# A change to a kernel

A Trainium2 kernel in raw Bass. Each change is traced through the code before it is run; then its result is given, and at the end why.

## The inputs

From the reference program:

~~~python
D_MODEL = 2048
BATCH = 1
SEQ = 256
DEPTH = 1
N_MEM = 256
D_MIX = 2 * D_MODEL
D_SSD = D_MIX // 2
D_SC = D_MIX - D_SSD
SSD_HEADDIM = 64
SSD_HEADS = D_SSD // SSD_HEADDIM
SSD_GROUPS = 4
SSD_STATE = 128
SSD_CONV = 4
SSD_CHUNK = 256
D_XBC = D_SSD + 2 * SSD_GROUPS * SSD_STATE
DT_MIN = 1e-3
DT_MAX = 1e-1
SC_CONV = 3
SC_GROUPS = 16
XA_HEADS = 4
XA_HEADDIM = 128
D_XA = XA_HEADS * XA_HEADDIM
D_FF = ((8 * D_MODEL + 3 * 256 - 1) // (3 * 256)) * 256
NORM_EPS = 1e-5
D_IN_PROJ = D_SSD + D_XBC + SSD_HEADS + 3 * D_SC
IN_SPLITS = [D_SSD,
             D_SSD + D_XBC,
             D_SSD + D_XBC + SSD_HEADS,
             D_SSD + D_XBC + SSD_HEADS + D_SC,
             D_SSD + D_XBC + SSD_HEADS + 2 * D_SC]
D_MIX_2 = D_MODEL
D_POOL = D_MIX_2 // 4
D_HYENA = 3 * D_MIX_2 // 8
D_GMLP = D_MIX_2 - D_POOL - D_HYENA
POOL_WINDOWS = (2, 4, 8, 16)
N_POOL_GROUPS = len(POOL_WINDOWS)
POOL_GROUP_DIM = D_POOL // N_POOL_GROUPS
HYENA_GROUP_DIM = 128
CHUNK = 128
def setup_inputs(seed=0):
    out = dict(first_inputs(seed))
    for name, value in second_inputs(seed + 1).items():
        if name != "x":
            out[name + "_2"] = value
    return out
def setup_inputs(seed=0):
    import zlib
    import numpy as np
    out = dict(_drawn_inputs(seed))
    spreads = {}
    factors = {'ssd_conv_b': 3.171,
     'd_skip': 6.956,
     'ssd_norm': 4.543,
     'sc_norm': 4.616,
     'mem_norm': 8.0,
     'norm_xa': 8.0,
     'norm_ffn': 4.46,
     'pool_b_2': 6.734,
     'hy_short_b_2': 8.0,
     'hy_filt_freq1_2': 8.0,
     'hy_filt_freq2_2': 23.059,
     'gm_ln_g_2': 3.082,
     'gm_ln_b_2': 8.0,
     'ffn_conv_b_2': 5.179,
     'norm_ffn_2': 3.046}
    for name, (base, spread) in spreads.items():
        noise = np.random.default_rng([zlib.crc32(name.encode()), seed]).standard_normal(out[name].shape)
        drawn = base * np.exp(spread * noise) if base else spread * noise
        out[name] = __import__('jax').numpy.asarray(drawn.astype(out[name].dtype))
    for name, factor in factors.items():
        out[name] = (out[name] * factor).astype(out[name].dtype)
    return out
~~~

## The kernel

This version passes the check below. Parts that the changes do not touch are left out, as marked.

~~~python
import concourse.bass as bass
from concourse import mybir
F32 = mybir.dt.float32
F32R = mybir.dt.float32r
ALU = mybir.AluOpType
ACT = mybir.ActivationFunctionType
AX = mybir.AxisListType
D = 2048
FT = 44
UN = 1024
NRAW = 4
NW = 4
AHEAD = 3
SC = 128.0 ** -0.5
PARAMS = [
    ("norm_mix", 16), ("conv_w", 96), ("conv_b", 24), ("ssd_norm", 16), ("d_skip", 16),
    ("sc_w", 48), ("sc_norm", 16), ("mem_norm", 16), ("norm_xa", 16), ("norm_ffn", 16),
    ("norm_final", 16), ("norm_mix_2", 16), ("pool_b", 4), ("pool_scale", 4), ("hy_w", 54),
    ("hy_b", 18), ("hy_skip", 6), ("norm_ffn_2", 16), ("fc_w", 264), ("fc_b", 88),
    ("norm_final_2", 16), ("dt_bias", 1), ("a_log", 1), ("f_b1", 1), ("f_fr1", 1), ("f_b2", 1),
    ("f_fr2", 1), ("rcnt", 64),
]
POFF = {}
# ... lines 24 to 27 left out
NPAR = _o
MAP = {}
_o = 0
for _n, _c in [("hT", 4096), ("X1", 8192), ("XG", 8192), ("raw", NRAW * UN), ("wh", NW * UN), ("wl", NW * UN),
               ("par", NPAR), ("ident", 128), ("ones", 128), ("gg", 16), ("T", 13 * 256), ("R", 6 * 264), ("RS", 512),
               ("A", 13824)]:
    MAP[_n] = _o
    _o += (_c + 7) // 8 * 8
NWORDS = _o
class Col:
    def __init__(self, n, kind, i, src, c, groups, X, w, kn, ph, first):
        self.n, self.kind, self.i, self.src, self.c = n, kind, i, src, c
        self.groups, self.X, self.w, self.kn, self.ph = groups, X, w, kn, ph
        self.first, self.last = first, first + len(groups) - 1
class Waits:
    def __init__(self, e):
        self.e, self.passed = e, {}
    def wait_ge(self, sem, n):
        if self.passed.get(id(sem), 0) < n:
            self.e.wait_ge(sem, n)
            self.passed[id(sem)] = n
EVAC = ("k", "u", "c", "b", "bc", "xs", "z", "q", "gate", "up", "hv", "hx1", "gv", "hx0", "pool", "gu")
CONV = {"c": 3, "bc": 4, "xs": 4, "hv": 3, "hx1": 3, "hx0": 3, "gate2": 3, "up2": 3}
def columns():
    cols, units = [], []
    def add(kind, i, src, c, groups, X, ph, w=256, kn=4):
        col = Col(len(cols), kind, i, src, c, list(groups), X, w, kn, ph, len(units))
        cols.append(col)
        units.extend((col, g) for g in col.groups)
# ... lines 57 to 109 left out
COLS, UNITS = columns()
NU = len(UNITS)
def of(kind):
    return [c for c in COLS if c.kind == kind]
def convs(col):
    return CONV.get(col.kind + "2" if col.kind in ("gate", "up") and col.ph == 4 else col.kind, 0)
# ... lines 116 to 131 left out
        for what, has in (("EV", c.kind in EVAC or c.kind == "r" or (c.kind == "rn" and c.ph == 3)), ("R", convs(c)),
                          ("S", c.kind in ("c", "b", "bc", "xs", "gate", "up", "hx1", "gv", "pool", "gu") or (c.kind == "rn" and c.i))):
# ... lines 134 to 141 left out
EVN, CVN, RTN, RDN, PREV = tables()
U_MEM = of("v")[-1].last
U_OSC = [[c for c in COLS if c.src == "w_osc"][7].last, [c for c in COLS if c.src == "w_osc"][-1].last]
U_OSSD = [c for c in COLS if c.src == "w_ossd"][-1].last
U_X1 = [max(c.last for c in COLS if c.X == "1" and c.ph == ph) for ph in range(5)]
U_O = [c for c in COLS if c.src == "w_o"][-1].last
U_DOWN = [[c for c in COLS if c.src == w] for w in ("w_down", "w_down_2")]
U_OUT2 = [c for c in COLS if c.src == "w_out_2"][-1].last
SSD0 = {}
def slot_reader(f, kt):
    if kt < 16:
        return U_O if f == 0 else U_OUT2
    return [c for c in U_DOWN[f] if c.groups[0] * 4 <= kt - 16 < c.groups[-1] * 4 + 4][-1].last
def schedule():
    at = {}
    def put(s, piece, i):
        at.setdefault(s, []).append((piece, i))
# ... lines 159 to 301 left out
                put(b + 6, "zk", 2 * hf + 1)
                for i in range(3):
                    put(b + 7 + i, "zim", 3 * hf + i)
                    put(b + 8 + i, "zi", 3 * hf + i)
                b += 11
        if c.kind == "gv":
            put(e + 2, "vgelu", c)
        if c.kind == "gv" and c.i == 2:
            b = e + 3
            for n in range(4):
                put(b + n, "vtm", n)
                put(b + n + 1, "vt", n)
            b += 5
            for st in range(2):
                for n in range(4):
                    put(b + st + n, "ln%d" % n, st)
            for n in range(6):
                put(b + 9 + n, "gmm", n)
                put(b + 10 + n, "gm", n)
        if c.kind == "pool":
            if c.i == 0:
                for n in range(3):
                    put(c.first + (4, 6, 7)[n], "hout", n)
            for i in range(2):
                put(e + 2 + i, "pool0", 2 * c.i + i)
                put(e + 4 + i, "pool1", 2 * c.i + i)
                put(e + 5 + i, "pool2", 2 * c.i + i)
        if c.kind == "gu":
            put(e + 2, "ugelu", c)
            put(e + 3, "umul", c)
    put(NU + 5, "store", 0)
    return at
PLAN = schedule()
STEPS = sorted(PLAN)
LASTSTEP = STEPS[-1]
def program(nc, T_):
    guards = []
    def sem(name):
        g = nc.semaphore(name)
        guards.append(g)
        return g.__enter__()
    BASE = (nc.sbuf_base + 31) // 32 * 32
    slab = nc.sbuf_tensor("slab", [128, NWORDS + 8], F32)
    slab.__enter__()
    def at(name, words, dt=F32, base=None):
        return nc.alloc_sbuf_tensor_at(name, [128, words], dt, offset=4 * MAP[base or name] + BASE)
    hT = at("hT", 4096)
    X1 = at("X1", 8192, F32R)
    XG = at("XG", 8192, F32R)
    Gf = at("Gf", 8192, F32, base="XG")
    raw = at("raw", NRAW * UN)
    wh = at("wh", NW * UN, F32R)
    wl = at("wl", NW * UN, F32R)
    par = at("par", NPAR)
    ident = at("ident", 128)
    ones = at("ones", 128)
    gg = at("gg", 16)
    Tt = at("T", 13 * 256)
    Rt = at("R", 6 * 264)
    RS = at("RS", 512)
    A = at("A", 13824)
    pguards = [nc.psum_tensor(f"ps{i}", [128, 512], F32) for i in range(8)]
    banks = [g.__enter__() for g in pguards]
    d_raw = [sem(f"d_raw{i}") for i in range(NRAW)]
    d_mem = [sem(f"d_mem{i}") for i in range(4)]
    d_x = [sem(f"d_x{i}") for i in range(4)]
    d_par, d_ident, d_mask, d_f1, d_f2, d_b2 = (sem("d_" + n) for n in ("par", "ident", "mask", "f1", "f2", "b2"))
    d_out = [sem(f"d_out{i}") for i in range(4)]
    hi, lo, mm = sem("hi"), sem("lo"), sem("mm")
    evA, evD, evS, cvA, cvV = (sem(n) for n in ("evA", "evD", "evS", "cvA", "cvV"))
    rA, rD, rP = sem("rA"), sem("rD"), sem("rP")
    mh, ml, x1h, x1l = sem("mh"), sem("ml"), sem("x1h"), sem("x1l")
    bsh, bsl, yh, yl, oh, ol, ph, pl, poh, pol, hoh, hol, guh, gul = (sem(n) for n in (
        "bsh", "bsl", "yh", "yl", "oh", "ol", "ph", "pl", "poh", "pol", "hoh", "hol", "guh", "gul"))
    sq, acc, fold, nmm, nsq, nv = (sem(n) for n in ("sq", "acc", "fold", "nmm", "nsq", "nv"))
    sq2, acc2, fold2, nmm2, fA, fv, hA, hP, og = (sem(n) for n in ("sq2", "acc2", "fold2", "nmm2", "fA", "fv", "hA", "hP", "og"))
    s_ones, s_pad, s_gg, mtP, memc_s, vc = (sem(n) for n in ("ones", "pad", "gg", "mtP", "memc", "vc"))
    cG, bG, bsq, gn, brA, br = (sem(n) for n in ("cG", "bG", "bsq", "gn", "brA", "br"))
    dtA, dtV, dtP, xbc, cb, cbv, zs = (sem(n) for n in ("dtA", "dtV", "dtP", "xbc", "cb", "cbv", "zs"))
    sT, sB, sx, sR, sE, sMg, sMv, sY, s4, s5, sS, s6 = (sem(n) for n in (
        "sT", "sB", "sx", "sR", "sE", "sMg", "sMv", "sY", "s4", "s5", "sS", "s6"))
    snm, snA, snv, yv = (sem(n) for n in ("snm", "snA", "snv", "yv"))
    qk, sm, dv, ex, pt, ptc, pv = (sem(n) for n in ("qk", "sm", "dv", "ex", "pt", "ptc", "pv"))
    gs, pr = sem("gs"), sem("pr")
    fP, fV, fl = sem("fP"), sem("fV"), sem("fl")
    zm, zP, zA, zfP, zfA, zkV, zkG, ziP, ziV, hoV = (sem(n) for n in (
        "zm", "zP", "zA", "zfP", "zfA", "zkV", "zkG", "ziP", "ziV", "hoV"))
    vg_s, vP, vA, lnV, lnA, lnG, gP, gV, ug, um = (sem(n) for n in (
        "vg", "vP", "vA", "lnV", "lnA", "lnG", "gP", "gV", "ug", "um"))
    s_cones, pV, pP, p2V, outV, outP = (sem(n) for n in ("cones", "pV", "pP", "p2V", "outV", "outP"))
    def P(name, i=0, p=128):
        return par[0:p, POFF[name] + i:POFF[name] + i + 1]
    def a_(off, n, p=128):
        return A[0:p, off:off + n]
    def tile(i, n=1):
        return Tt[:, 256 * i:256 * (i + n)]
    def EVb(c, i=0, n=1):
        return tile(2 * (c.n % 2) + i, n)
    def Sb(c, i=0, n=1):
        return tile(4 + 2 * (c.n % 2) + i, n)
    def Rb(c, i):
        k = 2 * (c.n % 2) + i
        return Rt[:, 264 * k:264 * k + 264]
    def bank(c, i):
        return banks[2 * (c.n % 2) + i]
    def hk(k, n=1):
        return hT[:, k * 256:(k + n) * 256]
    def Xhi(X, k):
        return X[:, k * 512:k * 512 + 256]
    def Xlo(X, k):
        return X[:, k * 512 + 256:k * 512 + 512]
    def rsb(ni):
        i = (ni + 1) % 2
        return RS[:, 256 * i:256 * i + 256]
    memT = a_(2048, 4096)
    memc = a_(6144, 2)
    kT = lambda i: a_(256 * i, 256)
    vv = lambda mt: a_(1024 + 512 * mt, 512)
    Uo, Co, Vo = ([a_(o + 256 * i, 256) for i in range(2)] for o in (12288, 12800, 13312))
    V2 = a_(13312, 512)
    gsq, gv_, gu_, gy_ = (a_(2048 + 512 * i, 512) for i in range(4))
    XS = lambda j: a_(2048 + 256 * (j % 8), 256)
    ZS = lambda j: a_(4096 + 256 * (j % 8), 256)
    BT = lambda g: a_(6144 + 256 * g, 256)
    CT = lambda g: a_(7168 + 256 * g, 256)
    cbm = lambda g: a_(8192 + 384 * g, 384)
    mask = a_(9728, 384)
    dtb = [a_(10112 + 256 * i, 256, 32) for i in range(8)]
    acs = dtb[7]
    dcol = a_(12160, 128)
    Dd = lambda q: a_((10112, 12288)[q], 768)
    Mm = lambda q: a_((10880, 13056)[q], 768)
    xdt = lambda q: a_((11648, 6144)[q], 256)
    sacc = lambda g: tile(8 + g % 2)
    srs = lambda g: Rt[:, 264 * (4 + g % 2) + 3:264 * (4 + g % 2) + 259]
    vT = tile(12)
    qT = lambda hd: a_(2048 + 256 * hd, 256)
    Pp = lambda hd: a_(3072 + 512 * hd, 512)
    PT = lambda hd: a_(5120 + 512 * hd, 512)
    st_ = lambda hd, st, i: a_(7168 + 16 * hd + 8 * st + i, 1)
    K5 = a_(0, 3840).rearrange("p (m c) -> p m c", m=5)
    Fm, IF = a_(3840, 1024), a_(4864, 1024)
    dec, w3, hf = a_(5888, 1536), a_(7424, 1536), a_(8960, 3072)
    feat, w1, w2 = a_(12032, 256, 33), a_(12288, 64, 33), a_(12352, 64, 64)
    fz, fk_, fz2 = (a_(12416 + 256 * i, 256, 64) for i in range(3))
    zT = lambda e_: a_(5888 + 256 * e_, 256)
    x0 = lambda e_: a_(7424 + 256 * e_, 256)
    vg = lambda e_: a_(8960 + 256 * e_, 256)
    ws, bs, wp = a_(10496, 768), a_(11264, 768), a_(12032, 512)
    ce, cones = a_(12544, 280), a_(12832, 256)
    gain2, zt, zf, vt = Gf[:, 0:1536], Gf[:, 2048:3584], Gf[:, 5120:6656].rearrange("p (m c) -> p m c", m=4), Gf[:, 6656:8192]
    zta, ztb, ztc = (Gf[:, 3584 + 384 * i:3584 + 384 * i + 384] for i in range(3))
    def norm_of(c):
        return 0 if c.kind == "k" else c.ph + 1
    def ev_done(c):
        if c.kind == "r":
            return rP, RTN[c.n]
        if c.kind == "rn":
            return (acc2, c.i) if c.i < 7 else (nmm2, 1)
        return evD, EVN[c.n]
    def s_done(c):
        n = 2 * c.i + 2
        if c.kind == "rn":
            return (acc, 7 * c.ph + 7 + c.i) if c.i < 7 else (nmm, c.ph + 2)
        return {"c": (cG, n), "b": (bG, n), "bc": (xbc, n), "xs": (xbc, n + 8), "gate": (pr, n), "up": (pl, n),
                "hx1": (zm, n), "gv": (vg_s, n), "pool": (pV, 7 * n), "gu": (gul, n)}[c.kind]
    def xtile(c, k):
        if c.X == "M":
            return XG, k, ml, k + 1
        if c.X == "1":
            return X1, k, x1l, 16 * c.ph + k + 1
        if c.X == "S":
            return XG, k, bsl, k + 1
# ... lines 475 to 481 left out
    def ev_out(c, i):
        if c.kind == "k":
            return kT(2 * c.i + i)
        if c.kind == "u":
            return Uo[i]
        if c.kind == "z":
            return ZS(2 * c.i + i)
        if c.kind == "q":
            return qT(2 * c.i + i)
        if c.kind != "c" and convs(c):
            return Rb(c, i)[:, 3:259]
        return Sb(c, i)
    def conv_out(c, i):
        if c.kind == "c":
            return Co[i]
        if c.kind == "hv":
            return zT(2 * c.i + i)
        if c.kind == "hx0":
            return x0(2 * c.i + i)
        return Sb(c, i)
    def conv_of(c, i):
        n = 2 * c.i + i
        return {"c": (1, "sc_w", 16, n, None), "bc": (0, "conv_w", 24, 16 + n, "conv_b"), "xs": (0, "conv_w", 24, n, "conv_b"),
                "hv": (2, "hy_w", 18, 12 + n, "hy_b"), "hx1": (2, "hy_w", 18, 6 + n, "hy_b"), "hx0": (2, "hy_w", 18, n, "hy_b"),
                "gate": (2, "fc_w", 88, n - 44, "fc_b"), "up": (2, "fc_w", 88, n, "fc_b")}[c.kind]
    def norm_gain(ph, k):
        if ph == 3:
            return gg[:, k:k + 1]
        return P({1: "norm_xa", 2: "norm_ffn", 4: "norm_ffn_2"}[ph], k)
    def sq_of(ni, p, c):
        if p == 0:
            return tile(10 if ni == 1 else 8, 2)
        return tile(4 + 2 * (p % 2), 2) if ni < 2 else Sb(c, 0, 2)
    RN = {c.ph + 1: [d for d in COLS if d.kind == "rn" and d.ph == c.ph] for c in of("rn")}
    MEAN = 1.0 / D
    EPS = [1e-5, 1e-5, 1e-5, 1e-5, 1e-5, 1e-6, 1e-6]
    def sync(e):
        w = Waits(e)
        def load(u):
            col, g = UNITS[u]
            r = u % NRAW
            if u >= NRAW:
                w.wait_ge(lo, u - NRAW + 1)
            e.dma_start(raw[:, r * UN:(r + 1) * UN], T_[col.src][col.c, g]).then_inc(d_raw[r], 16)
        for j in range(4):
            e.dma_start(memT[:, j * 1024:(j + 1) * 1024], T_["memT"][:, j * 1024:(j + 1) * 1024]).then_inc(d_mem[j], 16)
            load(j)
            if j == 0:
                e.dma_start(par[:, :], T_["par"]).then_inc(d_par, 16)
        e.dma_start(ident[:, :], T_["ident"]).then_inc(d_ident, 16)
        e.dma_start(mask, T_["mask"]).then_inc(d_mask, 16)
        for s in STEPS:
            for piece, i in PLAN[s]:
                if piece == "split":
                    if i + NRAW < NU:
                        load(i + NRAW)
                    if i < 4:
                        e.dma_start(hT[:, i * 1024:(i + 1) * 1024], T_["xT"][:, i * 1024:(i + 1) * 1024]).then_inc(d_x[i], 16)
                if piece == "fload":
                    w.wait_ge(ol, 4)
                    w.wait_ge(mm, U_O + 1)
                    for dst, name in ((feat, "feat"), (w1, "f_w1"), (w2, "f_w2"), (w3[0:64, :], "f_w3")):
                        e.dma_start(dst, T_[name]).then_inc(d_f1, 16)
                    for dst, name in ((Fm, "dftF"), (dec, "decay")):
                        e.dma_start(dst, T_[name]).then_inc(d_f2, 16)
                if piece == "bload":
                    w.wait_ge(fl, 12)
                    w.wait_ge(fV, 29)
                    w.wait_ge(mm, U_DOWN[0][-1].last + 1)
                    for dst, name in ((IF, "dftI"), (ws, "gm_ws"), (bs, "gm_bs"), (wp, "pool_w"), (gain2, "gm_gb")):
                        e.dma_start(dst, T_[name]).then_inc(d_b2, 16)
        for i in range(4):
            if i < 3:
                w.wait_ge(outV, i + 1)
            else:
                w.wait_ge(outP, 1)
            e.dma_start(T_["out"][:, i * 1024:(i + 1) * 1024], hT[:, i * 1024:(i + 1) * 1024]).then_inc(d_out[i], 16)
        for i in range(4):
            w.wait_ge(d_out[i], 16)
    def tensor(e):
        w = Waits(e)
        bb_n, sn_n = 0, 0
        def unit(u):
            c, g = UNITS[u]
            nb = 2 if c.w == 256 else 1
            if u == c.first and c.n > 1:
                p = COLS[c.n - 2]
                if p.kind == "v":
                    w.wait_ge(vc, 2 * p.i + 2)
                elif p.kind == "dt":
                    w.wait_ge(dtV, 1)
                elif p.kind in ("r", "rn"):
                    w.wait_ge(rD, RDN[p.n])
                else:
                    w.wait_ge(evD, EVN[p.n])
            w.wait_ge(lo, u + 1)
            for kk in range(c.kn):
                k = g * c.kn + kk
                X, kx, s, n = xtile(c, k)
                w.wait_ge(s, n)
                x = X[:, kx * 512:(kx + 1) * 512]
                st, sp = u == c.first and kk == 0, u == c.last and kk == c.kn - 1
                for i in range(nb):
                    b0 = (u % NW) * UN + kk * c.w
                    if c.kind != "v":
                        W1, W2 = wh[:, b0 + 128 * i:b0 + 128 * i + 128], wl[:, b0 + 128 * i:b0 + 128 * i + 128]
                        e.matmul(bank(c, i)[:, :], W1, x, start=st, stop=False)
                        t = e.matmul(bank(c, i)[:, 0:256], W2, x[:, 0:256], start=False, stop=sp)
                    else:
                        W1, W2 = wh[:, b0:b0 + 256], wl[:, b0:b0 + 256]
                        xh, xl = x[:, i * 128:i * 128 + 128], x[:, 256 + i * 128:384 + i * 128]
                        e.matmul(bank(c, i)[:, 0:256], xh, W1, start=st, stop=False)
                        e.matmul(bank(c, i)[:, 0:256], xh, W2, start=False, stop=False)
                        t = e.matmul(bank(c, i)[:, 0:256], xl, W1, start=False, stop=sp)
            t.then_inc(mm, 1)
        def turn(dst, src, n=128, p=128):
            return e.transpose(dst, src, ident[0:p, 0:p])
        for s in STEPS:
            if 0 <= s < NU:
                unit(s)
            for piece, i in PLAN[s]:
                if piece == "nmm":
                    b = banks[6 if i == 1 else 4]
                    a0 = tile(10 if i == 1 else 8)
                    w.wait_ge(s_ones, 1)
                    w.wait_ge(acc, 7 * i + 7)
                    if i == 2:
                        w.wait_ge(s4, 16)
                    if i == 3:
                        w.wait_ge(ol, 4)
                    if i == 4:
                        w.wait_ge(fl, 12)
                    if i == 5:
                        w.wait_ge(p2V, 4)
                    if i == 6:
                        w.wait_ge(nv, 30)
                    e.matmul(b[:, 0:256], ones[:, :], a0, start=True, stop=False)
                    w.wait_ge(fold, i + 1)
                    c7 = RN[i][7] if i > 1 else None
                    e.matmul(b[:, 0:256], ones[:, :], sq_of(i, 7, c7)[:, 0:256], start=False, stop=True).then_inc(nmm, 1)
                if piece == "nmm2":
                    w.wait_ge(acc2, 7)
                    w.wait_ge(fl, 12)
                    e.matmul(banks[5][:, 0:256], ones[:, :], tile(10), start=True, stop=False)
                    w.wait_ge(fold2, 1)
                    e.matmul(banks[5][:, 0:256], ones[:, :], EVb(RN[4][7]), start=False, stop=True).then_inc(nmm2, 1)
                if piece == "memT":
                    w.wait_ge(d_ident, 16)
                    w.wait_ge(nv, 5)
                    turn(banks[5][:, 0:128], rsb(0)[:, 0:128])
                    turn(banks[5][:, 128:256], rsb(0)[:, 128:256]).then_inc(mtP, 1)
                if piece == "bmm":
                    j = i.i
                    w.wait_ge(bsq, j + 1)
                    if j > 1:
                        w.wait_ge(br, 6 * (j - 2) + 1)
                    else:
                        w.wait_ge(memc_s, 1)
                        w.wait_ge(nv, 5)
                    e.matmul(banks[4 + j % 2][:, :], ones[:, :], gsq, start=True, stop=True).then_inc(gn, 1)
                if piece == "dt5":
                    w.wait_ge(dtV, 13)
                    for n, src in enumerate((acs, dtb[4])):
                        for st in range(2):
                            o = 64 * n + 32 * st
                            t = turn(banks[7][:, o:o + 32], src[:, 128 * st:128 * st + 128], p=32)
                    t.then_inc(dtP, 1)
                if piece == "cbm":
                    b = banks[6 + i % 2]
                    w.wait_ge(xbc, 4 + i + 1)
                    if i > 1:
                        w.wait_ge(cbv, i - 1)
                    else:
                        w.wait_ge(dtA, 6)
                        w.wait_ge(nv, 10)
                    e.matmul(b[:, 0:256], BT(i)[:, 0:128], CT(i)[:, 0:256], start=True, stop=True)
                    e.matmul(b[:, 256:384], BT(i)[:, 128:256], CT(i)[:, 128:256], start=True, stop=True).then_inc(cb, 1)
                if piece == "ssd0":
                    tb, bb = banks[4 + i % 2], banks[6 + i % 2]
                    w.wait_ge(xbc, 8 + i + 1)
                    if i > 1:
                        w.wait_ge(s4, i - 1)
                        w.wait_ge(sR, 4 * (i - 1))
                    else:
                        w.wait_ge(br, 6 * 7 + 1)
                        w.wait_ge(cbv, 4)
                    for st in range(2):
                        t = turn(tb[:, 128 * st:128 * st + 128], XS(i)[:, 128 * st:128 * st + 128])
                    t.then_inc(sT, 1)
                    w.wait_ge(dtV, 13)
                    if i % 2 == 0 and sn_n:
                        w.wait_ge(snv, 5 * (sn_n - 1) + 1)
                    for hh in range(2):
                        t = e.matmul(bb[:, 256 * hh:256 * hh + 256], ident[0:32, 2 * i + hh:2 * i + hh + 1].to_broadcast([32, 128]),
                                     acs, start=True, stop=True)
                    t.then_inc(sB, 1)
                    bb_n = i + 1
                if piece == "ssd3":
# ... lines 680 to 683 left out
                    for hh in range(2):
                        m = Mm(q)[:, 384 * hh:384 * hh + 384]
                        e.matmul(tb[64 * hh:64 * hh + 64, 256:512], xdt(q)[:, 64 * hh:64 * hh + 64], m[:, 0:256], start=True, stop=False)
                        t = e.matmul(tb[64 * hh:64 * hh + 64, 384:512], xdt(q)[:, 128 + 64 * hh:192 + 64 * hh], m[:, 256:384],
                                     start=False, stop=True)
                    t.then_inc(sY, 1)
                if piece == "sn0":
                    w.wait_ge(s6, 3 * i + 3)
                    w.wait_ge(sR, 4 * (bb_n - (bb_n + 1) % 2))
                    e.matmul(banks[6][:, 0:256], ones[:, :], sacc(i), start=True, stop=True).then_inc(snm, 1)
                    sn_n = i + 1
                if piece == "att0":
# ... lines 696 to 700 left out
                    for st in range(2):
                        t = e.matmul(b[:, 256 * st:256 * st + 256], qT(i)[:, 128 * st:128 * st + 128], kT(i), start=True, stop=True)
                    t.then_inc(qk, 1)
                if piece == "att3":
# ... lines 705 to 717 left out
                if piece == "fz1m":
                    w.wait_ge(d_f1, 64)
                    w.wait_ge(nv, 20)
                    e.matmul(banks[4][0:64, 0:256], w1, feat, start=True, stop=True).then_inc(fP, 1)
                if piece == "fz2m":
                    w.wait_ge(fl, 1)
                    e.matmul(banks[4][0:64, 0:256], w2, fz, start=True, stop=True).then_inc(fP, 1)
                if piece == "fhm":
                    st, c = i // 4, i % 4
# ... lines 727 to 729 left out
                    e.matmul(banks[4 + i % 4][:, 0:384], fz2[:, 128 * st:128 * st + 128], w3[0:64, 384 * c:384 * c + 384],
                             start=True, stop=True).then_inc(fP, 1)
                if piece == "fkm":
                    m, c = i // 2, i % 2
# ... lines 734 to 739 left out
                        t = e.matmul(banks[4 + i % 4][0:n, 0:384], Fm[:, 512 * st + n0:512 * st + n0 + n],
                                     src[:, 384 * c:384 * c + 384], start=(st == 0), stop=(st == 1))
                    t.then_inc(fP, 1)
                if piece == "ztm":
                    st, c = i // 2, i % 2
                    b = banks[4 + i % 2]
                    w.wait_ge(zm, 3 * c + 3)
                    w.wait_ge(fv, 1)
                    if i > 1:
                        w.wait_ge(zA, i - 1)
                    for n in range(3):
                        t = turn(b[:, 128 * n:128 * n + 128], zT(3 * c + n)[:, 128 * st:128 * st + 128])
                    t.then_inc(zP, 1)
                if piece == "zfm":
                    h2, m = i // 4, i % 4
                    b = banks[4 + i % 2]
                    w.wait_ge(zA, 4)
                    if i > 1:
                        w.wait_ge(zfA, i - 1)
                    if i > 3:
                        w.wait_ge(ziV, 3)
                    for st in range(2):
                        t = e.matmul(b[:, 0:384], Fm[:, 512 * st + 128 * m:512 * st + 128 * m + 128],
                                     zt[:, 768 * st + 384 * h2:768 * st + 384 * h2 + 384], start=(st == 0), stop=(st == 1))
                    t.then_inc(zfP, 1)
                if piece == "zim":
                    h2, n = i // 3, i % 3
                    b = banks[4 + i % 2]
                    w.wait_ge(zkV, 8 * h2 + 8)
                    w.wait_ge(d_b2, 80)
                    if i > 1:
                        w.wait_ge(ziV, i - 1)
                    for m in range(4):
                        t = e.matmul(b[:, 0:256], zf[:, m, 128 * n:128 * n + 128], IF[:, 256 * m:256 * m + 256],
                                     start=(m == 0), stop=(m == 3))
                    t.then_inc(ziP, 1)
                if piece == "vtm":
                    st, c = i // 2, i % 2
                    w.wait_ge(vg_s, 3 * c + 3)
                    if i > 1:
                        w.wait_ge(vA, i - 1)
                    for n in range(3):
                        t = turn(banks[6 + i % 2][:, 128 * n:128 * n + 128], vg(3 * c + n)[:, 128 * st:128 * st + 128])
                    t.then_inc(vP, 1)
                if piece == "gmm":
                    w.wait_ge(lnG, 4)
                    w.wait_ge(d_b2, 80)
                    if i > 1:
                        w.wait_ge(gV, i - 1)
                    for st in range(2):
                        t = e.matmul(banks[6 + i % 2][:, 128 * st:128 * st + 128], vt[:, 768 * st + 128 * i:768 * st + 128 * i + 128],
                                     ws[:, 128 * i:128 * i + 128], start=True, stop=True)
                    t.then_inc(gP, 1)
                if piece == "pool1":
                    w.wait_ge(pV, 7 * i + 7)
                    w.wait_ge(ziV, 6)
                    if i > 1:
                        w.wait_ge(p2V, i - 1)
                    e.matmul(banks[4 + i % 2][:, 0:256], wp[:, 128 * i:128 * i + 128], tile(8 + i), start=True, stop=True).then_inc(pP, 1)
    def scalar(e):
        w = Waits(e)
        def copy(out, in_, scale=1.0):
            return e.activation(out, in_, ACT.Copy, scale=scale)
        for s in STEPS:
            for piece, i in PLAN[s]:
                if piece == "split":
                    r, b = i % NRAW, i % NW
                    w.wait_ge(d_raw[r], 16 * (i // NRAW + 1))
                    if i >= NW:
                        w.wait_ge(mm, i - NW + 1)
                    copy(wh[:, b * UN:(b + 1) * UN], raw[:, r * UN:(r + 1) * UN]).then_inc(hi, 1)
                if piece == "mgain":
                    for k in (i, i + 1):
                        w.wait_ge(d_mem[k // 4], 16)
                        w.wait_ge(d_par, 16)
                        copy(Xhi(XG, k), memT[:, k * 256:(k + 1) * 256], P("mem_norm", k)).then_inc(mh, 1)
                if piece == "xgain":
                    for k in (i, i + 1):
                        w.wait_ge(d_x[k // 4], 16)
                        copy(Xhi(X1, k), hk(k), P("norm_mix", k)).then_inc(x1h, 1)
                if piece == "gain":
                    for n in range(2):
                        k = 2 * i.i + n
                        w.wait_ge(rD, RDN[i.n] - 1 + n)
                        w.wait_ge(mm, U_X1[i.ph - 1] + 1)
                        if i.ph == 3:
                            w.wait_ge(s_gg, 1)
                        copy(Xhi(X1, k), hk(k), norm_gain(i.ph, k)).then_inc(x1h, 1)
                if piece == "nsq":
                    ni, p = i
                    c = RN[ni][p] if ni > 1 else None
                    src = memT[:, 512 * p:512 * p + 512] if ni == 0 else hk(2 * p, 2)
                    if ni < 2:
                        w.wait_ge((d_mem, d_x)[ni][p // 2], 16)
                        if p > 2:
                            w.wait_ge(acc, 7 * ni + p - 2)
                        elif p and ni:
                            w.wait_ge(acc, 7)
                            w.wait_ge(nmm, 1)
                    else:
                        w.wait_ge(rD, RDN[c.n])
                        if p == 0:
                            w.wait_ge(nv, 5 * ni)
                            if ni == 2:
                                w.wait_ge(snv, 20)
                            if ni == 5:
                                w.wait_ge(pol, 4)
                        else:
                            w.wait_ge(*s_done(PREV["S", c.n]))
                    e.activation(sq_of(ni, p, c), src, ACT.Square).then_inc(sq, 1)
                if piece == "nsq2":
                    c = RN[4][i]
                    if i == 0:
                        w.wait_ge(s6, 12)
                    else:
                        w.wait_ge(*ev_done(PREV["EV", c.n]))
                    for n in range(2):
                        out = tile(10 + n) if i == 0 else EVb(c, n)
                        e.activation(out, hk(2 * i + n), ACT.Square, scale=P("norm_final", 2 * i + n)).then_inc(sq2, 1)
                if piece == "nfin":
                    w.wait_ge(nv, 5 * i + 1)
                    e.activation(tile(10 if i == 1 else 8), vT, ACT.Sqrt).then_inc(nsq, 1)
                if piece == "nfin2":
                    w.wait_ge(fv, 3)
                    e.activation(tile(10), vT, ACT.Sqrt).then_inc(fA, 1)
                if piece == "hscale":
                    w.wait_ge(x1l, 16 * 3 + i + 1)
                    w.wait_ge(sq, 8 * 5)
                    w.wait_ge(sq2, 16)
                    copy(hk(i), hk(i), P("norm_final", i)).then_inc(hA, 1)
                if piece == "ogain":
                    w.wait_ge(sq, 8 * 6 + i.i + 1)
                    for n in range(2):
                        k = 2 * i.i + n
                        copy(hk(k), hk(k), P("norm_final_2", k)).then_inc(og, 1)
                if piece == "memc":
                    w.wait_ge(mtP, 1)
                    copy(memc, banks[5][:, 0:256:128]).then_inc(memc_s, 1)
                if piece == "vcopy":
                    w.wait_ge(mm, i.last + 1)
                    w.wait_ge(memc_s, 1)
                    for mt in range(2):
                        copy(vv(mt)[:, 256 * i.i:256 * i.i + 256], bank(i, mt)[:, 0:256], memc[:, mt:mt + 1]).then_inc(vc, 1)
                if piece in ("ev", "res"):
                    w.wait_ge(mm, i.last + 1)
                    if PREV["EV", i.n]:
                        w.wait_ge(*ev_done(PREV["EV", i.n]))
                    for n in range(2):
                        copy(EVb(i, n), bank(i, n)[:, 256:512]).then_inc(evA if piece == "ev" else rA, 1)
                if piece == "conv":
                    for n in range(2):
                        off, wn, nch, ch, bn = conv_of(i, n)
                        if i.kind == "c":
                            w.wait_ge(cG, 2 * i.i + n + 1)
                            if i.i:
# ... lines 895 to 1008 left out
                    copy(Xhi(XG, i), banks[4 + i][:, 0:256]).then_inc(oh, 1)
                if piece == "gsilu":
                    for n in range(2):
                        if convs(i):
                            w.wait_ge(cvV, CVN[i.n] - 1 + n)
                        else:
                            w.wait_ge(evS, EVN[i.n] - 1 + n)
                        e.activation(Sb(i, n), Sb(i, n), ACT.Silu).then_inc(gs, 1)
                if piece == "prod":
                    for n in range(2):
                        kt = 2 * i.i + n
                        f, k = divmod(kt, FT)
                        w.wait_ge(pr, kt + 1)
                        w.wait_ge(mm, slot_reader(f, k) + 1)
                        copy(Xhi(XG, k % 16), Sb(i, n)).then_inc(ph, 1)
                if piece == "fz1":
                    w.wait_ge(fV, 7)
                    e.activation(fz, fz, ACT.Sin).then_inc(fl, 1)
                if piece == "fz2":
                    w.wait_ge(fV, 14)
                    e.activation(fz2, fz2, ACT.Sin).then_inc(fl, 1)
                if piece == "fk":
                    m, c = i // 2, i % 2
                    n = 128 if m < 4 else 1
                    w.wait_ge(fP, 11 + i)
                    if m == 4:
                        w.wait_ge(fV, 28)
                    copy(K5[0:n, m, 384 * c:384 * c + 384], banks[4 + i % 4][0:n, 0:384]).then_inc(fl, 1)
                if piece == "zt":
                    st, c = i // 2, i % 2
                    w.wait_ge(zP, i + 1)
                    w.wait_ge(mm, U_DOWN[0][-1].last + 1)
                    copy(zt[:, 768 * st + 384 * c:768 * st + 384 * c + 384], banks[4 + i % 2][:, 0:384]).then_inc(zA, 1)
                if piece == "zf":
                    w.wait_ge(zfP, i + 1)
                    if i > 3:
                        w.wait_ge(ziP, 3)
                    copy(zf[:, i % 4, :], banks[4 + i % 2][:, 0:384]).then_inc(zfA, 1)
                if piece == "hout":
                    w.wait_ge(zfP, 8)
                    w.wait_ge(zkV, 16)
                    for n in range(2):
                        w.wait_ge(hoV, 2 * i + n + 1)
                        copy(Xhi(XG, 4 + 2 * i + n), x0(2 * i + n)).then_inc(hoh, 1)
                if piece == "vgelu":
                    for n in range(2):
                        w.wait_ge(evS, EVN[i.n] - 1 + n)
                        e.activation(vg(2 * i.i + n), Sb(i, n), ACT.Gelu_apprx_tanh).then_inc(vg_s, 1)
                if piece == "vt":
                    st, c = i // 2, i % 2
                    w.wait_ge(vP, i + 1)
                    copy(vt[:, 768 * st + 384 * c:768 * st + 384 * c + 384], banks[6 + i % 2][:, 0:384]).then_inc(vA, 1)
                if piece == "ln0":
                    w.wait_ge(lnV, 9 * i + 4)
                    e.activation(vT[:, 32 * i + 15:32 * i + 16], vT[:, 32 * i + 14:32 * i + 15], ACT.Sqrt).then_inc(lnA, 1)
                if piece == "ugelu":
                    for n in range(2):
                        w.wait_ge(evS, EVN[i.n] - 1 + n)
                        e.activation(Sb(i, n), Sb(i, n), ACT.Gelu_apprx_tanh).then_inc(ug, 1)
                if piece == "umul":
                    w.wait_ge(ziP, 6)
                    w.wait_ge(gP, 6)
                    for n in range(2):
                        w.wait_ge(um, 2 * i.i + n + 1)
                        copy(Xhi(XG, 10 + 2 * i.i + n), Sb(i, n)).then_inc(guh, 1)
                if piece == "pool2":
                    w.wait_ge(p2V, i + 1)
                    w.wait_ge(lnG, 4)
                    copy(Xhi(XG, i), tile(8 + i)).then_inc(poh, 1)
    def vector(e):
        w = Waits(e)
        def tt(out, a, b, op):
            return e.tensor_tensor(out, a, b, op)
        def ts(out, a, s1, s2, op0, op1=None):
            return e.tensor_scalar(out, a, s1, s2, op0, op1) if op1 is not None else e.tensor_scalar(out, a, s1, s2, op0)
        def stt(out, a, s1, b, op0, op1):
            return e.scalar_tensor_tensor(out, a, s1, b, op0, op1)
        w.wait_ge(d_par, 16)
        tt(gg[:, :], par[:, POFF["norm_final"]:POFF["norm_final"] + 16], par[:, POFF["norm_mix_2"]:POFF["norm_mix_2"] + 16],
           ALU.mult).then_inc(s_gg, 1)
        for s in STEPS:
            for piece, i in PLAN[s]:
                if piece == "split":
                    r, b = i % NRAW, i % NW
                    w.wait_ge(hi, i + 1)
                    tt(wl[:, b * UN:(b + 1) * UN], raw[:, r * UN:(r + 1) * UN], wh[:, b * UN:(b + 1) * UN].bitcast(F32),
                       ALU.subtract).then_inc(lo, 1)
                if piece == "mgain":
                    for k in (i, i + 1):
                        w.wait_ge(mh, k + 1)
                        stt(Xlo(XG, k), memT[:, k * 256:(k + 1) * 256], P("mem_norm", k), Xhi(XG, k).bitcast(F32),
                            ALU.mult, ALU.subtract).then_inc(ml, 1)
                if piece == "xgain":
                    for k in (i, i + 1):
                        w.wait_ge(x1h, k + 1)
                        stt(Xlo(X1, k), hk(k), P("norm_mix", k), Xhi(X1, k).bitcast(F32), ALU.mult, ALU.subtract).then_inc(x1l, 1)
                if piece == "gain":
                    for n in range(2):
                        k = 2 * i.i + n
                        w.wait_ge(x1h, 16 * i.ph + k + 1)
                        stt(Xlo(X1, k), hk(k), norm_gain(i.ph, k), Xhi(X1, k).bitcast(F32), ALU.mult, ALU.subtract).then_inc(x1l, 1)
                if piece == "nsq" and i[1] == 7:
                    ni = i[0]
                    b = sq_of(ni, 7, RN[ni][7] if ni > 1 else None)
                    w.wait_ge(sq, 8 * ni + 8)
                    tt(b[:, 0:256], b[:, 0:256], b[:, 256:512], ALU.add).then_inc(fold, 1)
                if piece == "nsq2" and i == 7:
                    b = EVb(RN[4][7], 0, 2)
                    w.wait_ge(sq2, 16)
                    tt(b[:, 0:256], b[:, 0:256], b[:, 256:512], ALU.add).then_inc(fold2, 1)
                if piece == "nfin":
                    ps, y, u = banks[6 if i == 1 else 4][:, 0:256], rsb(i), tile(10 if i == 1 else 8)
                    w.wait_ge(nmm, i + 1)
                    w.wait_ge(nv, 5 * i)
                    if i == 2:
                        w.wait_ge(snv, 20)
                        w.wait_ge(mtP, 1)
                    if i == 5:
                        w.wait_ge(fv, 8)
                        w.wait_ge(lnV, 18)
                    ts(vT, ps, MEAN, EPS[i], ALU.mult, ALU.add).then_inc(nv, 1)
                    w.wait_ge(nsq, i + 1)
                    w.wait_ge(evS, [0, 0, EVN[of("k")[1].n], EVN[of("z")[7].n], EVN[of("q")[1].n], EVN[of("gu")[2].n],
                                    EVN[COLS[-1].n]][i])
                    if i == 6:
                        w.wait_ge(hP, 16)
                    e.reciprocal(y, u).then_inc(nv, 1)
                    w.wait_ge(nv, 5 * i + 2)
                    tt(u, y, y, ALU.mult).then_inc(nv, 1)
                    w.wait_ge(nv, 5 * i + 3)
                    stt(u, u, -0.5, vT, ALU.mult, ALU.mult).then_inc(nv, 1)
                    w.wait_ge(nv, 5 * i + 4)
                    stt(y, u, 1.5, y, ALU.add, ALU.mult).then_inc(nv, 1)
                if piece == "nfin2":
                    u, y, r1 = tile(10), tile(11), rsb(4)
                    w.wait_ge(nmm2, 1)
                    w.wait_ge(nv, 25)
                    stt(vT, banks[5][:, 0:256], MEAN, r1, ALU.mult, ALU.mult).then_inc(fv, 1)
                    w.wait_ge(fv, 1)
                    tt(vT, vT, r1, ALU.mult).then_inc(fv, 1)
                    w.wait_ge(fv, 2)
                    ts(vT, vT, 1e-6, None, ALU.add).then_inc(fv, 1)
                    w.wait_ge(fA, 1)
                    e.reciprocal(y, u).then_inc(fv, 1)
                    w.wait_ge(fv, 4)
                    tt(u, y, y, ALU.mult).then_inc(fv, 1)
                    w.wait_ge(fv, 5)
                    stt(u, u, -0.5, vT, ALU.mult, ALU.mult).then_inc(fv, 1)
                    w.wait_ge(fv, 6)
                    stt(y, u, 1.5, y, ALU.add, ALU.mult).then_inc(fv, 1)
                    w.wait_ge(fv, 7)
                    w.wait_ge(evS, EVN[[c for c in COLS if c.src == "w_up"][-1].n])
                    tt(rsb(3), r1, y, ALU.mult).then_inc(fv, 1)
                if piece == "ev":
                    c = i
# ... lines 1164 to 1529 left out
        def add(out, a, b, op=ALU.add):
            return e.tensor_tensor(out, a, b, op)
# ... lines 1532 to 1626 left out
def kernel(**inputs):
# ... lines 1628 to 1632 left out
    I = {k: np.asarray(v) for k, v in inputs.items()}
    def pack(w, n=256, k=4):
        r, c = w.shape
        return np.ascontiguousarray(w.reshape(r // (128 * k), k, 128, c // n, n).transpose(3, 0, 2, 1, 4)).reshape(
            c // n, r // (128 * k), 128, k * n)
    def cols(v):
        return v.reshape(-1, 128).T
    def taps(w):
        return w.reshape(-1, 128).T
    def pad(v):
        o = np.zeros((128, 1), f)
        o[:v.shape[0], 0] = v
        return o
# ... lines 1646 to 1661 left out
    def fm(x):
        return np.ascontiguousarray(x.T.reshape(-1, 128, 256).transpose(1, 0, 2)).reshape(128, -1)
# ... lines 1664 to 1671 left out
    P = {
# ... lines 1673 to 1699 left out
    def rows(m, k):
        return np.ascontiguousarray(m.astype(f).reshape(k, 128, -1).transpose(1, 0, 2)).reshape(128, -1)
# ... lines 1702 to 1712 left out
    arr["gm_gb"] = np.ascontiguousarray(np.broadcast_to(
        np.concatenate([I["gm_ln_g_2"][0], I["gm_ln_b_2"][0]])[None, :], (128, 1536)))
    nc = bacc.Bacc("TRN2", target_bir_lowering=False, num_devices=1)
    T_ = {k: nc.dram_tensor(f"in_{k}", v.shape, mybir.dt.from_np(v.dtype), kind="ExternalInput").ap() for k, v in arr.items()}
    T_["out"] = nc.dram_tensor("out_0", (128, 4096), F32, kind="ExternalOutput").ap()
# ... lines 1718 to 1722 left out
~~~

## The check

Each version is built for the chip and then run in the instruction-level simulator with its race detector on. The run must end, and the outputs must be finite and agree with the reference within bounds. A version can fail by a data race, a semaphore race, a deadlock, NaN or inf, wrong values, a read of memory that it has not written, or a refusal by the build. The simulator fills memory that was never written with NaN and refuses most reads of bytes that still belong to an earlier tile. The race detector takes semaphore waits and drains, with what follows from them, as order. Queue order serves between TensorE's matmuls and transposes, except in the row-tile case below; on another engine it does not order a compute instruction's write after an earlier compute instruction's read, whatever the distance. It also counts as data races, when nothing orders them, two engines on one PSUM bank and 32-partition quadrant, reads included; two matmuls from different row tiles of one tiling mode into one bank and quadrant; and two Pool instructions in which different Q7 cores both read or both write the same 16 partitions, the cores being counted from each operand's start partition. A wait on an engine's compute instruction covers its earlier compute instructions. Most reads of SBUF or PSUM bytes last written under another tensor's name are refused, padding included.

## Change 1, to the kernel above

~~~diff
--- before.py
+++ after.py
@@ -376,6 +376,7 @@
     sq, acc, fold, nmm, nsq, nv = (sem(n) for n in ("sq", "acc", "fold", "nmm", "nsq", "nv"))
     sq2, acc2, fold2, nmm2, fA, fv, hA, hP, og = (sem(n) for n in ("sq2", "acc2", "fold2", "nmm2", "fA", "fv", "hA", "hP", "og"))
     s_ones, s_pad, s_gg, mtP, memc_s, vc = (sem(n) for n in ("ones", "pad", "gg", "mtP", "memc", "vc"))
+    wz, wP = sem("wz"), sem("wP")
     cG, bG, bsq, gn, brA, br = (sem(n) for n in ("cG", "bG", "bsq", "gn", "brA", "br"))
     dtA, dtV, dtP, xbc, cb, cbv, zs = (sem(n) for n in ("dtA", "dtV", "dtP", "xbc", "cb", "cbv", "zs"))
     sT, sB, sx, sR, sE, sMg, sMv, sY, s4, s5, sS, s6 = (sem(n) for n in (
@@ -596,6 +597,25 @@
             t.then_inc(mm, 1)
         def turn(dst, src, n=128, p=128):
             return e.transpose(dst, src, ident[0:p, 0:p])
+        zw, zx = X1[:, 6144:6272], X1[:, 6400:7424]
+        w.wait_ge(wz, 1)
+        for n in range(16):
+            e.matmul(banks[4 + n % 2][:, 0:256], zw, zx[:, 0:256], start=True, stop=True)
+        for n in range(6):
+            e.matmul(banks[4][:, :], zw, zx[:, 0:512], start=n == 0, stop=n == 5)
+        for n in range(8):
+            e.matmul(banks[5][:, 0:256], zw, zx[:, 0:256], start=n == 0, stop=n == 7)
+        for n in range(6):
+            e.matmul(banks[4 + n % 2][:, :], zw, zx[:, 0:512], start=n < 2, stop=n > 3)
+        for n in range(8):
+            e.matmul(banks[6][:, 0:128], zw, zx[:, 0:128], start=n == 0, stop=n == 7)
+        for n in range(4):
+            b = zx.rearrange("p (a b) -> p a b", a=2)[:, :, 0:256]
+            e.matmul(banks[7][:, :], zw, b, start=n == 0, stop=n == 3)
+        for n in range(3):
+            e.matmul(banks[4][:, :], zw, zx[:, 0:512], start=n == 0, stop=False)
+            t = e.matmul(banks[4][:, 0:256], zw, zx[:, 0:256], start=False, stop=n == 2)
+        t.then_inc(wP, 1)
         for s in STEPS:
             if 0 <= s < NU:
                 unit(s)
@@ -814,6 +834,7 @@
                         w.wait_ge(d_par, 16)
                         copy(Xhi(XG, k), memT[:, k * 256:(k + 1) * 256], P("mem_norm", k)).then_inc(mh, 1)
                 if piece == "xgain":
+                    w.wait_ge(wP, 1)
                     for k in (i, i + 1):
                         w.wait_ge(d_x[k // 4], 16)
                         copy(Xhi(X1, k), hk(k), P("norm_mix", k)).then_inc(x1h, 1)
@@ -1083,6 +1104,7 @@
             return e.tensor_scalar(out, a, s1, s2, op0, op1) if op1 is not None else e.tensor_scalar(out, a, s1, s2, op0)
         def stt(out, a, s1, b, op0, op1):
             return e.scalar_tensor_tensor(out, a, s1, b, op0, op1)
+        e.memset(X1[:, 6144:7424].bitcast(F32), 0.0).then_inc(wz, 1)
         w.wait_ge(d_par, 16)
         tt(gg[:, :], par[:, POFF["norm_final"]:POFF["norm_final"] + 16], par[:, POFF["norm_mix_2"]:POFF["norm_mix_2"] + 16],
            ALU.mult).then_inc(s_gg, 1)
~~~

### Trace

1. Hunks in order.
 - Semaphore list: `wz, wP = sem("wz"), sem("wP")`, two new semaphores.
 - `tensor`: before the step loop, a wait on `wz`, then zero matmuls reading X1 words 6144..6271 and 6400..7167, writing banks 4, 5, 6 and 7. The last one increments `wP`.
 - `scalar`: `w.wait_ge(wP, 1)` at the head of `xgain`.
 - `vector`: the first instruction becomes a memset of X1 words 6144..7423 through `.bitcast(F32)`, incrementing `wz`.

2. Are there enough semaphores, and are the names free? Counting the printed ones: d_raw, d_mem, d_x give 12. The six load semaphores make 18, d_out 22, hi/lo/mm 25, ev/cv 30, r 33, mh..x1l 37, the fourteen pairs 51. Then sq.. 57, sq2.. 66, ones.. 72, cG.. 78, dtA.. 85, sT.. 97, snm.. 101, qk.. 108, gs/pr 110, fP.. 113, zm.. 123, vg.. 133, cones.. 139. Two more make 141, below the 256 on the core, of which some are reserved. `wP` differs from `wp` (pool_w) by case, so that lambda-area name is not overwritten. The new Python names `zw`, `zx` clash with nothing printed, and `w` exists in all three functions before its new use.

3. Does every byte read by the new matmuls get written first, under the same name? The stationary `zw` is 128 words from 6144. `zx` is 1024 words, 6400 to 7423. The memset covers 1280 words, 6144 to 7423, so both fit. The gap 6272..6399 is written and not read. The view is `X1[...]` with only its dtype cast, so the bytes stay X1's. X1 has 8192 words, so no bound is crossed. The tensor queue waits `wz` at 1 before its first matmul. Every value is finite zero.

4. Widths and groups, loop by loop.
 - 16 trips: banks 4, 5, 4, ..., columns 0:256, each start and stop, thus closed.
 - 6 trips on bank 4, 512 columns (2 KiB, one bank): n=0 starts, n=5 stops.
 - 8 trips on bank 5, 256 columns: n=0 starts, n=7 stops.
 - 6 trips alternating: n=0 starts bank 4, n=1 starts bank 5, n=2,3 accumulate, n=4 stops bank 4 and n=5 stops bank 5. `start=n < 2` and `stop=n > 3` match the parity.
 - 8 trips on bank 6, 128 columns, opened and closed.
 - 4 trips on bank 7: closed at n=3.
 - 3 double trips on bank 4: n=0 opens with all 512 columns; the last narrow matmul carries stop. Is the half 256:512 left open? Stop has no effect on the chip's bits, as the Trainium skill's PSUM page says of `last_mm`. The form is also that of `unit`, where the 512-wide matmul has `stop=False` and the 256-wide one has `sp`.

5. Is the three-dimensional operand legal? `zx.rearrange("p (a b) -> p a b", a=2)` gives [128, 2, 512], and the slice `[:, :, 0:256]` gives [128, 2, 256], with starts at words 6400 and 6912, the last word read being 7167. That is 512 moving elements for a [128, 512] output. The partition dimension comes first, and later dims are element steps inside X1's row. The element counts agree. Whether the builder demands the same rank on both sides is not stated; the moving pattern is at the 512-column limit and not over it.

6. Is the dtype legal? Both matmul operands are F32R, as in `unit`, where `W1` and `x` are F32R. The output is fp32 PSUM. The memset writes an F32 view, a 4-byte dtype in SBUF. Could the build demand that an F32R operand be produced by an instruction that writes F32R? The other printed producers (`copy(Xhi(X1, k), ...)`, `stt(Xlo(X1, k), ...)`) do write F32R views, and this memset is the exception. The Trainium skill does not say there is such a rule. Zero needs no rounding, so the value is exact either way. This remains a builder question the page cannot settle.

7. Do the warm-up matmuls leave state that later groups inherit? Later users of banks 4..7 begin with `start=True` or are transposes: `nmm` on bank 4 or 6, `turn` into bank 5 for memT, `bmm` on 4 + j % 2, `cbm` on 6 + i % 2. A start clears the bank's bits over the quadrants written, so no later sum adds to the warm-up. Even an addition would add zero. Bits left set in columns 256:512 of bank 4 meet `bmm`'s full-width start.

8. Can another engine touch banks 4..7 during the warm-up? Scalar's first such read, `memc`, waits `mtP`, and vector's `nfin` waits `nmm`; both are raised by TensorE instructions after the warm-up, and a wait on one of them covers the earlier matmuls. GpSimd cannot reach PSUM. `unit` uses `banks[2 * (c.n % 2) + i]`, banks 0..3. Within TensorE, all new matmuls use all 128 rows, and queue order serves among them. The later 32-row matmuls of `ssd0` come behind waits such as `br` and `cbv`.

9. Is the overwrite of the zeros ordered? Xhi(X1, 12) is 6144..6399, Xlo(X1, 12) 6400..6655, Xhi 13 starts at 6656, Xlo 13 at 6912, Xhi 14 at 7168 and ends at 7423. The scalar writes come after `w.wait_ge(wP, 1)`. `wP` is raised by the last matmul, which covers all earlier ones, and these followed `wz`. So both the memset and the reads lie before the scalar write. Xlo 12 is a vector write behind `w.wait_ge(x1h, k + 1)` with value 13; `x1h` comes from a scalar copy issued after the wP wait. Scalar → x1h → vector carries the order over. Xlo 14 begins at 7424 and is outside the memset.

10. Who else might write or read X1 before `xgain`? `gain` waits `mm` at `U_X1[i.ph - 1] + 1`, which comes later. `unit` with X "1" waits `x1l`. The gpsimd body is left out, though the printed X1 accesses show no role for it. The DMAs printed ahead of `fload` write memT, raw, par, ident, mask, hT; none overlaps X1.

11. Can it deadlock? Vector's memset has no wait in front of it and precedes `w.wait_ge(d_par, 16)`. Tensor waits only for `wz`. Scalar's wait on `wP` depends on tensor's preamble alone, which waits on no scalar or DMA event. The splits at i < 4 run freely, since `mm` waits come only at i >= 4, and the units that the later splits before the first `xgain` wait for follow the preamble. No cycle exists. `Waits.passed` drops the repeated wP waits harmlessly. Each of `wz` and `wP` has one increment and is never cleared, so no other increment can meet their waits.

12. Weighing. No order is missing and no value changes. The riskiest new access is the scalar write of Xhi(X1, 12) over words that TensorE read as `zw`; `w.wait_ge(wP, 1)` in `xgain` closes it, with the vector side closed through `x1h`. What remains is the builder: the F32-view memset feeding F32R matmuls and the 3-D moving operand against a 2-D output. Neither meets a known rule. The forecast is that the version passes, with a refusal by the build as the leading alternative.

Verdict before the run: it passes the check (chance of passing: 83 in 100).

### Result

The version passed the check. It also gave the right result on a Trainium2 chip.

## Why change 1 passed

A near version was refused by the build:

~~~text
AssertionError: memset: ap has dtype dt.float32r, which MEMSET cannot write (the compiler back end fails NEFF generation with NCC_IXCG864, an ISA check); memset a float32 bitcast of the access pattern instead, ap.bitcast(dt.float32), which fills it with the constant's float32 bits (a float32r matmul truncates the low 12 mantissa bits of whatever the tile holds)
  line 1740, in kernel: program(nc, T_)
  line 1641, in program: block.vector(vector)
  line 1107, in vector: e.memset(X1[:, 6144:7424], 0.0).then_inc(wz, 1)
~~~

From that version to this one:

~~~diff
--- before.py
+++ after.py
@@ -1105,5 +1105,5 @@
         def stt(out, a, s1, b, op0, op1):
             return e.scalar_tensor_tensor(out, a, s1, b, op0, op1)
-        e.memset(X1[:, 6144:7424], 0.0).then_inc(wz, 1)
+        e.memset(X1[:, 6144:7424].bitcast(F32), 0.0).then_inc(wz, 1)
         w.wait_ge(d_par, 16)
         tt(gg[:, :], par[:, POFF["norm_final"]:POFF["norm_final"] + 16], par[:, POFF["norm_mix_2"]:POFF["norm_mix_2"] + 16],
~~~

The riskiest point is the first vector instruction, `e.memset(X1[:, 6144:7424].bitcast(F32), 0.0)`. `X1` is declared F32R. The near version's memset took `X1[:, 6144:7424]` directly, and the build stopped with "ap has dtype dt.float32r, which MEMSET cannot write". The two versions differ only in `.bitcast(F32)`. The deciding rule comes from the message: a memset may not write float32r but may write a float32 bitcast of the same access pattern. This run shows the build accepts that memset as the writer of bytes that F32R matmuls then read. Zero is the same value in both dtypes.

The rest is held by two semaphores. `w.wait_ge(wz, 1)` puts the memset before every new matmul. `w.wait_ge(wP, 1)` in `xgain` holds the scalar writes of `Xhi(X1, 12)` to `Xhi(X1, 14)`, which lie within words 6144 to 7423, until the last new matmul; by the check's rule, a wait on it covers the earlier ones. The vector writes of `Xlo` follow through `w.wait_ge(x1h, k + 1)`. Neither wait was removed in any run shown (not run). The PSUM results are never used: printed later groups in banks 4 to 7 open with `start=True` or are transposes.

The trace in hindsight. The decisive steps are 3, 6 and 9: coverage of the memset, its F32 view, and the order before `xgain` overwrites the zeros. Step 7 is false in "Bits left set in columns 256:512 of bank 4 meet `bmm`'s full-width start": `bmm` waits `w.wait_ge(nv, 5)`, which needs `nmm` 0, whose `start=True` on bank 4 has already cleared the whole bank's bits. The outcome is unchanged. Step 2 says "the fourteen pairs" where the line declares fourteen semaphores in seven pairs; its running totals are right. Step 6 left open whether F32R operands need an F32R producer, and step 5 whether a 3-D moving operand may feed a 2-D output; the pass settles the first only for this memset, and the second for these operands. Step 6 did not see that `.bitcast(F32)` is itself required. Step 10 touched the left-out gpsimd body and rested on the printed accesses.

To carry over. When a change adds a memset on a tile declared float32r, check that it writes a float32 bitcast of the access pattern; then check that the tile's real producers wait for the last matmul that reads the filled words.
